# A change to a kernel

A Trainium2 kernel in raw Bass. Each change is traced through the code before it is run; then its result is given, and at the end why.

## The inputs

From the reference program:

~~~python
D_MODEL = 1024
BATCH = 1
SEQ = 1024
DEPTH = 2
DEC_BATCH = 8
DEC_SEQ = 4
PAST_LEN = 8192
PAGE_SIZE = 128
MIX_WIDTH = D_MODEL
MLA_DIM = MIX_WIDTH // 2
RWKV_DIM = MIX_WIDTH // 4
CONV_DIM = MIX_WIDTH - MLA_DIM - RWKV_DIM
MLA_HEADS = 8
MLA_V_DIM = MLA_DIM // MLA_HEADS
MLA_NOPE_DIM = 64
MLA_ROPE_DIM = 32
MLA_Q_RANK = 192
MLA_KV_RANK = 128
ROPE_THETA = 10000.0
ATTN_SCALE = (MLA_NOPE_DIM + MLA_ROPE_DIM) ** -0.5
Q_BLOCK = 128
RWKV_HEAD_DIM = 64
RWKV_HEADS = RWKV_DIM // RWKV_HEAD_DIM
DECAY_LORA = 64
ICLR_LORA = 64
GATE_LORA = 128
GN_EPS = 64e-5
CONV_WIDTH = 3
MLA_PROJ = MLA_Q_RANK + MLA_KV_RANK + MLA_ROPE_DIM
RWKV_PROJ = 3 * RWKV_DIM + DECAY_LORA + ICLR_LORA + GATE_LORA
CONV_PROJ = 3 * CONV_DIM
IN_COLS = MLA_PROJ + RWKV_PROJ + CONV_PROJ
N_GROUPS = 4
EXPERTS_PER_GROUP = 8
N_EXPERTS = N_GROUPS * EXPERTS_PER_GROUP
TOP_K = 2
EXPERT_FF = 256
MOE_BLOCK = 128
ALPHA = (2 * DEPTH) ** 0.25
BETA = (8 * DEPTH) ** -0.25
LN_EPS = 1e-5
RMS_EPS = 1e-6
~~~

The reference program's inputs, by name, type and shape:

~~~text
x_prompt: float32 [1, 1024, 1024]
x_sample: float32 [8, 4, 1024]
cache_ckv: float32 [2, 640, 128, 128]
cache_krope: float32 [2, 640, 128, 32]
state_wkv: float32 [2, 8, 4, 64, 64]
state_shift: float32 [2, 8, 1024]
state_conv: float32 [2, 8, 2, 256]
page_table: int32 [8, 64]
ln_in_g: float32 [1024]
ln_in_b: float32 [1024]
w_in: float32 [2, 1024, 2144]
g_qn: float32 [2, 192]
w_uq: float32 [2, 192, 8, 96]
g_kvn: float32 [2, 128]
w_uk: float32 [2, 128, 8, 64]
w_uv: float32 [2, 128, 8, 64]
mu_shift: float32 [2, 1024]
w0: float32 [2, 256]
w_decay: float32 [2, 64, 256]
a0: float32 [2, 256]
w_iclr: float32 [2, 64, 256]
w_gate_out: float32 [2, 128, 256]
k_k: float32 [2, 256]
k_a: float32 [2, 256]
r_k: float32 [2, 4, 64]
lnx_g: float32 [2, 256]
lnx_b: float32 [2, 256]
conv_w: float32 [2, 3, 256]
w_out: float32 [2, 1024, 1024]
ln1_g: float32 [2, 1024]
ln1_b: float32 [2, 1024]
w_group_router: float32 [2, 1024, 4]
b_group_router: float32 [2, 4]
w_expert_router: float32 [2, 1024, 32]
b_expert_router: float32 [2, 32]
w_exp_gate: float32 [2, 32, 1024, 256]
w_exp_up: float32 [2, 32, 1024, 256]
w_exp_down: float32 [2, 32, 256, 1024]
ln2_g: float32 [2, 1024]
ln2_b: float32 [2, 1024]
~~~

## The kernel

This version passes the check below. Parts that the changes do not touch are left out, as marked.

~~~python
from contextlib import ExitStack
import numpy as np
import concourse.bass as bass
from concourse import mybir
F32 = mybir.dt.float32
I32 = mybir.dt.int32
U32 = mybir.dt.uint32
ACT = mybir.ActivationFunctionType
ALU = mybir.AluOpType
AX = mybir.AxisListType
ds = bass.ds
L, D, P = 2, 1024, 128
SEQ, NB, NT = 1024, 8, 4
NPT = SEQ // P
TILES = NPT + 1
WS = NB * NT
TOK = SEQ + WS
PAGE, NPAGES, POOL = 128, 64, 640
QR, KR, RR = 192, 128, 32
# ... lines 20 to 23 left out
RH = 4
SCALE = (64 + 32) ** -0.5
ALPHA = (2 * L) ** 0.25
NE, FF, BLK = 32, 256, 128
NBLK = -(-TOK * 2 // BLK) - 1 + NE
# ... lines 29 to 33 left out
C_MP, C_MS = 384, 384 + 5 * 128
C_HEAD = C_MS + 5 * 32
C_HSEL = C_HEAD + 128
# ... lines 37 to 47 left out
C_END = C_MH + 1
# ... lines 49 to 51 left out
R_END = 868
# ... lines 53 to 96 left out
class Track:
    START = 256
    def __init__(self, before, stages):
        self.len, self.base, self.steps, at = {}, {}, {}, 0
# ... lines 101 to 107 left out
        self.before = [name for name, _, _ in before]
        self.next = 0
    def at(self, l, stage, i, step):
        k = self.base[stage] + self.steps[stage].index(step) + 1 + self.START
        if stage in self.before:
            return i * self.len[stage] + k if self.len[stage] else k
        return l * self.layer + i * self.len[stage] + (k + self.prologue)
    def begin(self, stage):
        self.stage, self.next = stage, 0
    def mark(self, step):
        assert self.steps[self.stage][self.next] == step, (self.stage, step, self.steps[self.stage][self.next])
        self.next += 1
# ... lines 120 to 130 stand in the diff
    pe_att = ["s0"] + sum([([f"s{h + 1}"] if h + 1 < NH else []) + [f"pt{h}"] + ([f"a{h - 1}"] if h else []) + [f"o{h}"]
                           for h in heads], []) + [f"a{NH - 1}"]
    act_att = sum([[f"p{h}", f"pt{h}", f"o{h}"] for h in heads], [])
    dve_att = ["s0"] + sum([([f"s{h + 1}"] if h + 1 < NH else []) + [f"pt{h}"] for h in heads], []) + ["a"]
    g4 = range(4)
    pe = Track([("init", 1, [])], [
        ("w", 1, ["wc"]), ("mix", NPT, PE_RW + PE_INV + ["u0", "st0", "u1", "st1"] + pe_att + ["mixT"]),
        ("smix", 1, PE_RW + PE_INV + ["u0", "st0"]),
# ... lines 139 to 159 stand in the diff
        def sb(name, shape, dt=F32):
            return ctx.enter_context(nc.sbuf_tensor(name, shape, dt))
        def sem(name):
            return ctx.enter_context(nc.semaphore(name))
        pe_t, act_t, dve_t, pool_t = tracks()
        pe_done, act_done, dve_done, pool_done = sem("pe_done"), sem("act_done"), sem("dve_done"), sem("pool_done")
        consts_in, x_in, ln_in, h_stored = sem("consts_in"), sem("x_in"), sem("ln_in"), sem("h_stored")
        w_in_s, w_out_s, h_in, rows_out, mix_out = sem("w_in_s"), sem("w_out_s"), sem("h_in"), sem("rows_out"), sem("mix_out")
        st_out, pages_in = sem("st_out"), sem("pages_in")
# ... lines 169 to 175 stand in the diff
        ckvs = big[:, 0:64 * KR].rearrange("p (v c) -> p v c", v=64)
        krs = big[:, 8192:8192 + 64 * RR]
        kT = [big[:, 10240 + 512 * b:10752 + 512 * b] for b in range(2)]
        krT4 = [big[:, 11264 + 128 * b:11392 + 128 * b] for b in range(2)]
        pS = big[:, 11520:13568]
        pST = [big[:, 13568 + 512 * b:14080 + 512 * b] for b in range(2)]
        w_out = big[:, 0:8192].rearrange("p (k n) -> p k n", k=8)
# ... lines 183 to 189 stand in the diff
        cst = sb("cst", [P, C_END])
        ident, ones = cst[:, C_ID:C_ID + P], cst[:, C_ONES:C_ONES + P]
        vec, vech = sb("vec", [P, V_END]), sb("vech", [P, 6])
        rows = sb("rows", [P, R_END])
# ... lines 194 to 203 left out
        h_t, hT = sb("h_t", [P, D]), sb("hT", [P, 8, P])
        rowt, ss, tmpr = sb("rowt", [P, MLA]), sb("ss", [P, 4]), sb("tmpr", [P, 256])
        cqT, qlT, qr, qrT = sb("cqT", [P, 2, P]), sb("qlT", [P, 8, P]), sb("qr", [P, 256]), sb("qrT", [RR, 8, P])
        prw = sb("prw", [P, 8 * (P + 1)])
        prv = prw[:, :].rearrange("p (f t) -> p f t", f=8)
        tokm = prw[:, 0:1024].rearrange("p (f t) -> p f t", f=8)
        carry = sb("carry", [P, 8, 1])
        shp = sb("shp", [P, 8, WS])
        xs = hT
        cvp, cvt, cvy = sb("cvp", [P, 2, P + 2]), sb("cvt", [P, 2, P]), sb("cvy", [P, 2, P])
        cvs = sb("cvs", [P, 2 * NB * 6])
        th, sg = sb("th", [64, P]), sb("sg", [P, P])
        tw, ta, lw, l0, l1, e_p, e_n, e_x, kk, kt, bt, at_, rt, t1, t2 = (
# ... lines 217 to 227 left out
        wT, mv, u2, u, yt, yt2 = (sb(n, [P, 256]) for n in "wT mv u2 u yt yt2".split())
        ST = sb("ST", [P, 2, 64])
        stS = sb("stS", [P, NB, 2, 64])
        gn = sb("gn", [P, 16])
# ... lines 232 to 240 left out
        dsel, nsel = sb("dsel", [P, 32]), sb("nsel", [32, 32])
        lg = sb("lg", [P, TILES, 36])
        gates = sb("gates", [P, 2, TILES])
# ... lines 244 to 250 stand in the diff
        pA, pB, pC, pD = (ps[:, 1024 * k:1024 * k + 1024] for k in range(4))
        def v3(t, n, w=P):
            return t[:, 0:n * w].rearrange("p (a b) -> p a b", a=n)
        def bc(t, shape):
            return t.unsqueeze(len(shape) - 1).to_broadcast(shape)
# ... lines 256 to 268 left out
        xd, mixd, ybd, idd = scratch["xd"], scratch["mixd"], scratch["ybd"], scratch["idd"]
        block = ctx.enter_context(nc.Block())
        @block.sync
        def _(sp):
            sp.dma_start(cst[:], a["cst"]).then_inc(consts_in, 16)
# ... lines 274 to 278 left out
            sp.sem_inc(h_stored, 16)
# ... lines 280 to 290 left out
            with sp.Fori(0, L) as l:
# ... lines 292 to 300 left out
                def tile_io(i, n, kind, W):
# ... lines 302 to 310 left out
                    sp.wait_ge(dve_done, dve_t.at(l, kind, i if kind == "mix" else 0, "rows"))
# ... lines 312 to 322 left out
                sp.wait_ge(dve_done, dve_t.at(l, "smix", 0, "idx"))
# ... lines 324 to 327 left out
                sp.dma_start(big[:, 0:8192], a["w_out"][ds(l, 1)].rearrange("l p n -> (l p) n")).then_inc(w_out_s, 16)
# ... lines 329 to 331 left out
                with sp.Fori(0, TILES) as i:
# ... lines 333 to 338 left out
                    sp.dma_start(xd[ds(i * P, P)], o_x).then_inc(x_out, 16)
                sp.dma_start(lnr[:], a["ln2"][ds(l, 1)].to_broadcast([P, 2 * D])).then_inc(w_out_s, 16)
                sp.dma_start(idd[0:CAP], a["zero_ids"]).then_inc(ids_init, 16)
# ... lines 342 to 358 stand in the diff
                    sp.dma_start(y_dram[ds(i * P, P)], c_h).then_inc(h_stored, 16)
            sp.wait_ge(h_stored, 16 * (TILES * (L + 1) + 1))
# ... lines 361 to 363 left out
        def _(pool):
            def rsqrt(x, shape):
                mh = cst[:shape[0], C_MH:C_MH + 1]
                return pool.tensor_tensor(x, x, (bc(mh, shape) if len(shape) == 3 else mh.to_broadcast(shape)), ALU.pow)
            def roots(l, i, kind, W):
                pool_t.begin(kind)
# ... lines 370 to 376 stand in the diff
                pool_t.begin(kind)
                pool.wait_ge(dve_done, dve_t.at(l, kind, i, "v"))
                rsqrt(lnt[:, 2:3], [P, 1]).then_inc(pool_done, pool_t.mark("rstd"))
            pool.sem_inc(pool_done, Track.START)
            with pool.Fori(0, TILES) as i:
                ln_root(0, i, "ln")
            with pool.Fori(0, L) as l:
# ... lines 384 to 386 left out
                with pool.Fori(0, NB) as b:
                    pool.wait_ge(pe_done, pe_t.at(l, "smix", 0, "cv"))
# ... lines 389 to 391 left out
                    pool.sem_inc(pool_holds, 1)
                    for g in range(4):
                        pool.indirect_dma_start(big[:, 2048 * g:2048 * g + 2048], None, a["cache_ckv"],
                                                bass.IndirectOffsetOnAxis(ap=pcur[:, g:g + 1], axis=0)).then_inc(pages_in, 16)
                        pool.indirect_dma_start(krs[:, 512 * g:512 * g + 512], None, a["cache_kr"],
                                                bass.IndirectOffsetOnAxis(ap=pcur[:, g:g + 1], axis=0)).then_inc(pages_in, 16)
                with pool.Fori(0, TILES) as i:
                    ln_root(l, i, "out")
                pool.wait_ge(dve_done, dve_t.at(l, "route", 0, "idx"))
                pool.wait_ge(ids_init, 16 * l + 16)
                pool.sem_inc(pool_holds, 1)
# ... lines 403 to 414 stand in the diff
                    pool.sem_inc(pool_holds, 1)
                    pool.indirect_dma_start(c_a, None, ybd[:], bass.IndirectOffsetOnAxis(ap=gcur[:, 0:1], axis=0)).then_inc(ya_in, 16)
                    pool.indirect_dma_start(c_b, None, ybd[:], bass.IndirectOffsetOnAxis(ap=gcur[:, 1:2], axis=0)).then_inc(ya_in, 16)
                    ln_root(l, i, "comb")
        @block.tensor
        def _(pe):
            def tr(out, in_, w=P):
                return pe.transpose(out, in_, ident[:w, :w])
            def mm(out, lhsT, rhs, start, stop, skip=True):
                return pe.matmul(out, lhsT, rhs, start=start, stop=stop, skip_group_check=skip)
            def hold(needed=True):
                if needed:
                    pe.sem_inc(pe_holds, 1)
            def rwkv_and_projections(l, i, kind, W):
                t = pe_t
                def A(step):
                    return act_t.at(l, kind, i, step)
                def V(step):
                    return dve_t.at(l, kind, i, step)
# ... lines 434 to 441 left out
                m.then_inc(pe_done, t.mark("hT"))
                pe.wait_ge(act_done, A("hT"))
# ... lines 444 to 447 left out
                m.then_inc(pe_done, t.mark("mla"))
# ... lines 449 to 453 left out
                pe.wait_ge(dve_done, V("rows"))
# ... lines 455 to 458 left out
                tr(pA[0:32, 3 * P:3 * P + W], rowt[:W, 320:352], W).then_inc(pe_done, t.mark("mlaT"))
                pe.wait_ge(act_done, A("mlaT"))
# ... lines 461 to 466 left out
                pe.wait_ge(dve_done, V("qr"))
# ... lines 468 to 470 left out
                m.then_inc(pe_done, t.mark("qrT"))
                pe.wait_ge(act_done, A("th"))
                pe.wait_ge(dve_done, V("sg"))
                hold(W < P)
                for f in range(2):
                    mm(pA[:, f * P:f * P + W], wlora[0:64, f * P:f * P + P], th[:, :W], True, True)
                    mm(pA[:, 512 + f * P:512 + f * P + W], wlora[64:128, f * P:f * P + P], xs[64:128, 6, :W], True, True)
                mm(pA[:W, 768:1024], sg[:, :W], wgate[:], True, True).then_inc(pe_done, t.mark("lora"))
                pe.wait_ge(dve_done, V("kk"))
# ... lines 480 to 487 stand in the diff
                for q, src in enumerate((xs[:, 4:6, :], bt, kt, at_)):
                    for f in range(2):
                        tr(pB[:W, (2 * q + f) * P:(2 * q + f + 1) * P], src[:, f, :W])
                for f in range(2):
                    m = mm(pA[:W, 1016 + 2 * f:1018 + 2 * f], t2[:, f, :W], cst[:, C_HSEL:C_HSEL + 2], True, True)
                m.then_inc(pe_done, t.mark("tokm"))
# ... lines 494 to 497 left out
                m.then_inc(pe_done, t.mark("gram"))
                pe.wait_ge(act_done, A("tokm"))
                pe.wait_ge(dve_done, V("gram"))
# ... lines 501 to 503 left out
                m.then_inc(pe_done, t.mark("mv"))
                x, xT = gD, gDT
                for r in range(ROUNDS):
                    if r:
                        pe.wait_ge(act_done, A(f"sq{r - 1}"))
                        pe.wait_ge(dve_done, V(f"sq{r - 1}"))
# ... lines 510 to 514 left out
                    x, xT = (gX, gXT) if r % 2 == 0 else (gD, gDT)
                    pe.wait_ge(act_done, A(f"sq{r}"))
                    pe.wait_ge(dve_done, V(f"sq{r}"))
                    if r:
                        pe.wait_ge(dve_done, V(f"rr{r - 1}"))
# ... lines 520 to 561 left out
            with pe.Fori(0, L) as l:
# ... lines 563 to 569 left out
                with pe.Fori(0, NPT) as i:
                    rwkv_and_projections(l, i, "mix", P)
                    def A(step):
                        return act_t.at(l, "mix", i, step)
                    def V(step):
                        return dve_t.at(l, "mix", i, step)
# ... lines 576 to 647 left out
                with pe.Fori(0, NB) as b:
                    pe_t.begin("satt")
                    n = l * NB + b
                    def A(step):
                        return act_t.at(l, "satt", b, step)
                    def V(step):
                        return dve_t.at(l, "satt", b, step)
# ... lines 655 to 717 left out
                with pe.Fori(0, TILES) as i:
# ... lines 719 to 731 left out
                    m.then_inc(pe_done, pe_t.mark("xT"))
                    pe.wait_ge(act_done, act_t.at(l, "out", i, "xT"))
                    pe.wait_ge(dve_done, dve_t.at(l, "out", i - 1, "lg"))
                    for k in range(8):
                        m = mm(pC[:, 0:36], o_xT[:, k * P:k * P + P], wr[:, k, :], k == 0, k == 7)
                    m.then_inc(pe_done, pe_t.mark("lg"))
                pe_t.begin("route")
# ... lines 739 to 771 stand in the diff
                return act.activation(out, in_, ACT.Copy)
            def rwkv_and_projections(l, i, kind, W):
                t = act_t
                t.begin(kind)
                def Pe(step):
                    return pe_t.at(l, kind, i, step)
                def V(step):
                    return dve_t.at(l, kind, i, step)
                tok = i if kind == "mix" else NPT
                act.wait_ge(pe_done, Pe("hT"))
                cp(hT[:, :, :W], v3(pA, 8)[:, :, :W]).then_inc(act_done, t.mark("hT"))
                act.wait_ge(pe_done, Pe("mla"))
                act.activation(tmpr[:W, 0:QR], pB[:W, 0:QR], ACT.Square, scale=QR ** -0.5, accum_out=ss[:W, 0:1])
                act.activation(sqj[:W, 0:KR], pB[:W, QR:QR + KR], ACT.Square, scale=KR ** -0.5, accum_out=ss[:W, 1:2]).then_inc(act_done, t.mark("ssq"))
                act.wait_ge(pe_done, Pe("rw"))
# ... lines 787 to 791 left out
                cp(prv[:, :, 1:W + 1], v3(pC, 8)[:, :, :W]).then_inc(act_done, t.mark("rwc"))
                act.wait_ge(pe_done, Pe("mlaT"))
# ... lines 794 to 797 left out
                cp(one(kvR[:W, ds(tok, 1), :]), rowt[:W, QR:QR + KR]).then_inc(act_done, t.mark("mlaT"))
                act.wait_ge(pe_done, Pe("q"))
                cp(qlT[:, :, :W], v3(pB, 8)[:, :, :W]).then_inc(act_done, t.mark("q"))
                act.wait_ge(pe_done, Pe("qrT"))
                cp(qrT[:, :, :W], v3(pA, 8)[0:RR, :, :W]).then_inc(act_done, t.mark("qrT"))
                act.wait_ge(dve_done, V("xs"))
# ... lines 804 to 829 left out
            with act.Fori(0, L) as l:
# ... lines 831 to 834 left out
                with act.Fori(0, NPT) as i:
                    rwkv_and_projections(l, i, "mix", P)
                    def Pe(step):
                        return pe_t.at(l, "mix", i, step)
                    def V(step):
                        return dve_t.at(l, "mix", i, step)
# ... lines 841 to 853 left out
                    cp(mixT[:, 0:6, :], v3(pA, 6)).then_inc(act_done, act_t.mark("mixT"))
                rwkv_and_projections(l, 0, "smix", WS)
                with act.Fori(0, NB) as b:
                    act_t.begin("satt")
                    def Pe(step):
                        return pe_t.at(l, "satt", b, step)
                    def V(step):
                        return dve_t.at(l, "satt", b, step)
                    act.wait_ge(pe_done, pe_t.at(l, "satt", b - 1, "pv"))
                    cp(qcur[:].rearrange("p (h t) -> p h t", h=NH), qlT[:, :, ds(NT * b, NT)]).then_inc(act_done, act_t.mark("cur"))
                    for g in range(16):
# ... lines 865 to 867 left out
                        cp(krT4[g % 2], pD[:, 896 * (g % 2):896 * (g % 2) + P]).then_inc(act_done, act_t.mark(name))
                    act.wait_ge(dve_done, V("neg"))
                    act.activation(pS, ps[:, 0:2048], ACT.Exp, bias=sm[:, 2:3], scale=SCALE, accum_out=sm[:, 3:4])
                    act.activation(pn[:], sn[:], ACT.Exp, bias=sm[0:32, 2:3], scale=SCALE, accum_out=sm[0:32, 4:5]).then_inc(act_done, act_t.mark("exp"))
                    act.wait_ge(pe_done, Pe("pnT"))
                    cp(pnT[:], pD[0:32, 736:768]).then_inc(act_done, act_t.mark("pnT"))
                    for g in range(4):
                        act.wait_ge(pe_done, Pe(f"pt{g}"))
                        cp(pST[g % 2], pC[:, 512 * (g % 2):512 * (g % 2) + 512]).then_inc(act_done, act_t.mark(f"pt{g}"))
                act_t.begin("sfin")
                act.wait_ge(pe_done, pe_t.at(l, "sfin", 0, "mixT"))
                cp(mixT[:, 0:6, :WS], v3(pA, 6)[:, :, :WS]).then_inc(act_done, act_t.mark("mixT"))
                with act.Fori(0, TILES) as i:
                    act_t.begin("out")
                    act.wait_ge(pe_done, pe_t.at(l, "out", i, "xT"))
                    cp(o_xT, pA).then_inc(act_done, act_t.mark("xT"))
                act_t.begin("route")
                act.wait_ge(dve_done, dve_t.at(l, "route", 0, "g"))
# ... lines 886 to 908 stand in the diff
                return dve.tensor_tensor(out, x, y, op)
            def layer_norm(l, i, kind, x, out):
# ... lines 911 to 916 left out
                dve.wait_ge(pool_done, pool_t.at(l, kind, i, "rstd"))
# ... lines 918 to 922 left out
            def rwkv_and_projections(l, i, kind, W):
# ... lines 924 to 928 left out
                def Pe(step):
                    return pe_t.at(l, kind, i, step)
                def A(step):
                    return act_t.at(l, kind, i, step)
# ... lines 933 to 939 left out
                dve.tensor_scalar(ss[:W, 2:4], ss[:W, 0:2], 1e-6, None, ALU.add).then_inc(dve_done, t.mark("ssx"))
# ... lines 941 to 990 left out
                tt(mixT[:, 6:8, :W], cvy[:, :, :W], c6[:, 0:2], ALU.mult).then_inc(dve_done, t.mark("conv"))
# ... lines 992 to 1003 left out
                tt(xs[:, :, :W], xs[:, :, :W], cur, ALU.add).then_inc(dve_done, t.mark("xs"))
                dve.wait_ge(act_done, A("th"))
                dve.tensor_scalar(sg[:, :W], sg[:, :W], 0.5, 0.5, ALU.mult, ALU.add).then_inc(dve_done, t.mark("sg"))
# ... lines 1007 to 1009 left out
                tt(t1[:, :, :W], kk[:, :, :W], kk[:, :, :W], ALU.mult).then_inc(dve_done, t.mark("kk"))
                dve.wait_ge(act_done, A("lora"))
# ... lines 1012 to 1020 left out
                    dve.drain()
                    src, k = dst, 2 * k
# ... lines 1023 to 1032 stand in the diff
                tt(bt[:, :, :W], kk[:, :, :W], ta[:, :, :W], ALU.mult)
                dve.drain()
                tt(t1[:, :, :W], t1[:, :, :W], bc(vech[:, 4:6], [P, 2, W]), ALU.add)
                tt(bt[:, :, :W], bt[:, :, :W], e_n[:, :, :W], ALU.mult)
                dve.drain()
                tt(kt[:, :, :W], xk, t1[:, :, :W], ALU.mult)
# ... lines 1039 to 1043 left out
                tt(kt[:, :, :W], kt[:, :, :W], e_n[:, :, :W], ALU.mult).then_inc(dve_done, t.mark("rkv"))
                dve.wait_ge(pe_done, Pe("gram"))
# ... lines 1046 to 1053 left out
                tt(gRT[:W, :, :W], gDT[:W, :, :W], eye, ALU.add).then_inc(dve_done, t.mark("gram"))
                for r in range(ROUNDS):
                    dve.wait_ge(pe_done, Pe(f"sq{r}"))
                    dve.tensor_copy((gXT if r % 2 == 0 else gDT)[:W, :, :W], v3(pC[:, 512:1024], 4)[:W, :, :W]).then_inc(dve_done, t.mark(f"sq{r}"))
                    dve.wait_ge(pe_done, Pe(f"rr{r}"))
                    tt(gR[:W, :, :W], gR[:W, :, :W], v3(pD, 4)[:W, :, :W], ALU.add)
                    tt(gRT[:W, :, :W], gRT[:W, :, :W], v3(pD[:, 512:1024], 4)[:W, :, :W], ALU.add).then_inc(dve_done, t.mark(f"rr{r}"))
                dve.wait_ge(pe_done, Pe("off1"))
                dve.tensor_copy(gDT[:W, :, :W], v3(pC[:, 512:1024], 4)[:W, :, :W]).then_inc(dve_done, t.mark("off1"))
# ... lines 1063 to 1107 left out
            def route(l):
# ... lines 1109 to 1114 left out
                def first(out, vals, best, rev, n):
# ... lines 1116 to 1216 left out
            with dve.Fori(0, L) as l:
# ... lines 1218 to 1227 left out
                    def Pe(step):
                        return pe_t.at(l, "mix", i, step)
                    def A(step):
                        return act_t.at(l, "mix", i, step)
# ... lines 1232 to 1273 left out
                for f in range(2):
                    last = e_p[:, f, :WS].rearrange("p (b t) -> p b t", b=NB)[:, :, NT - 1:NT]
# ... lines 1276 to 1279 left out
                dve.tensor_copy(sm[:, 5:6], ones[:, 0:1]).then_inc(dve_done, dve_t.mark("idx"))
                with dve.Fori(0, NB) as b:
                    dve_t.begin("satt")
                    def Pe(step):
                        return pe_t.at(l, "satt", b, step)
# ... lines 1285 to 1316 left out
                with dve.Fori(0, TILES) as i:
# ... lines 1318 to 1321 left out
                    dve.wait_ge(x_out, 16 * n + 16)
                    dve.wait_ge(w_out_s, 48 * l + 32)
                    dve.scalar_tensor_tensor(o_h, o_h, ALPHA, pB, ALU.mult, ALU.add)
                    dve.drain()
                    layer_norm(l, i, "out", o_h, o_x).then_inc(dve_done, dve_t.mark("x"))
# ... lines 1327 to 1351 stand in the diff
                    dve.wait_ge(xc_in, 16 * n + 16)
                    dve.wait_ge(w_out_s, 48 * l + 48)
# ... lines 1354 to 1360 left out
                    layer_norm(l, i, "comb", c_x, c_h).then_inc(dve_done, dve_t.mark("x"))
def feature_major(v, f):
    return np.moveaxis(v.reshape(v.shape[:-1] + (f, P)), -1, 0)
def layout(I):
    g = {k: np.asarray(v) for k, v in I.items()}
    A = {}
# ... lines 1367 to 1395 left out
    cv = np.zeros((L, P, 2, NB, 6), np.float32)
# ... lines 1397 to 1411 left out
def kernel(**inputs):
# ... lines 1413 to 1418 left out
    scratch = {n: nc.dram_tensor(n, s, t).ap() for n, s, t in
# ... lines 1420 to 1439 left out
~~~

## The check

Each version is built for the chip and then run in the instruction-level simulator with its race detector on. The run must end, and the outputs must be finite and agree with the reference within bounds. A version can fail by a data race, a semaphore race, a deadlock, NaN or inf, wrong values, a read of memory that it has not written, or a refusal by the build. The simulator fills memory that was never written with NaN and refuses most reads of bytes that still belong to an earlier tile.

## Change 1, to the kernel above

~~~diff
--- before.py
+++ after.py
@@ -120,11 +120,11 @@
         return 1
 ROUNDS = 3
 CH = P // 2
-PE_RW = ["hT", "mla", "rw", "cv", "mlaT", "q", "qrT", "lora", "kks", "tokm", "gram", "mv"]
+PE_RW = ["hT", "mla", "rw", "cv", "mlaT", "q", "qrT", "lora", "kks", "kkb", "tokm", "gram", "mv"]
 PE_INV = [x + str(r) for r in range(ROUNDS) for x in ("sq", "rr")] + ["off1", "off2", "off3", "wt"]
 ACT_RW = ["hT", "ssq", "rwc", "mlaT", "q", "qrT", "th", "lora", "exps", "tokm", "mv"]
 ACT_INV = ["sq" + str(r) for r in range(ROUNDS)] + ["off1", "off2", "wt"]
-DVE_RW = ["ssx", "rows", "qr", "conv", "xs", "sg", "kk", "logs", "kkx", "rkv", "gram"]
+DVE_RW = ["ssx", "rows", "qr", "conv", "xs", "sg", "kk", "logs", "kkx", "kkr", "rkv", "gram"]
 DVE_INV = [x + str(r) for r in range(ROUNDS) for x in ("sq", "rr")] + ["off1", "off2", "off3", "wt"]
 def tracks():
     heads = range(NH)
@@ -139,21 +139,22 @@
         ("satt", NB, ["new"] + sum([[f"k{g}a", f"k{g}b", f"k{g}c", f"k{g}d"] for g in g4], []) +
          ["scores", "mrow", "mbc", "pnT"] + [f"pt{g}" for g in g4] + ["pv"]),
         ("sfin", 1, ["a", "mixT"]), ("out", TILES, ["out", "xT", "lg"]), ("route", 1, ["rank"]),
-        ("moe", NBLK, ["xT", "gu", "hT", "dn"]), ("comb", TILES, [])])
+        ("moe0", 1, ["xT0", "-", "--", "gu0", "xT1"]), ("moe", NBLK, ["dn", "hT", "gu", "xT"]), ("moeN", 1, ["dn"]), ("comb", TILES, [])])
     act = Track([("init", 1, [])], [
         ("w", 1, ["wc"]), ("mix", NPT, ACT_RW + ACT_INV + act_att + ["mixT"]), ("smix", 1, ACT_RW + ACT_INV),
         ("satt", NB, ["cur"] + sum([[f"k{g}a", f"k{g}b", f"k{g}c", f"k{g}d"] for g in g4], []) +
          ["exp", "pnT"] + [f"pt{g}" for g in g4]),
         ("sfin", 1, ["mixT"]), ("out", TILES, ["xT"]), ("route", 1, ["e1", "e2"]),
-        ("moe", NBLK, ["xT", "gu", "hT", "dn"]), ("comb", TILES, [])])
+        ("moe0", 1, ["xT0", "gu0", "xT1"]), ("moe", NBLK, ["dn", "hT", "gu", "xT"]), ("moeN", 1, ["dn"]), ("comb", TILES, [])])
     dve = Track([("init", 1, ["zero"]), ("ln", TILES, ["v", "x"])], [
         ("w", 1, ["vec"]), ("mix", NPT, DVE_RW + DVE_INV + ["u0", "st0", "u1", "st1", "hnx", "yn"] + dve_att),
         ("smix", 1, DVE_RW + DVE_INV + ["u0", "st0", "hnx", "yn", "idx"]),
         ("satt", NB, ["cur"] + ["new", "max", "mrow", "neg", "den", "o"]),
         ("sfin", 1, ["a"]), ("out", TILES, ["v", "x", "lg"]), ("route", 1, ["g", "d", "E", "idx"]),
-        ("moe", NBLK, ["idx", "hid", "yb"]), ("comb", TILES, ["idx", "v", "x"])])
+        ("moe0", 1, ["hid0"]), ("moe", NBLK, ["yb", "hid"]), ("moeN", 1, ["yb"]), ("comb", TILES, ["idx", "v", "x"])])
     pool = Track([("ln", TILES, ["rstd"])], [("mix", NPT, ["rstd", "kkn", "hn"]), ("smix", 1, ["rstd", "kkn", "hn"]),
-                                             ("out", TILES, ["rstd"]), ("comb", TILES, ["rstd"])])
+                                             ("out", TILES, ["rstd"]),
+                                             ("moe", NBLK, ["idx"]), ("comb", TILES, ["rstd"])])
     return pe, act, dve, pool
 def build(nc, a, o, scratch):
     with ExitStack() as ctx:
@@ -169,7 +170,7 @@
         mixT_in, hx_in, x_out, ids_init, ids_out, ids_in = (sem("mixT_in"), sem("hx_in"), sem("x_out"), sem("ids_init"),
                                                            sem("ids_out"), sem("ids_in"))
         pe_holds, pool_holds = sem("pe_holds"), sem("pool_holds")
-        xb_in, wgu_in, wdn_in, yb_out = sem("xb_in"), [sem("wgu_in0"), sem("wgu_in1")], [sem("wdn_in0"), sem("wdn_in1")], sem("yb_out")
+        xb_in, wgu_in, wdn_in, yb_out = [sem("xb_in0"), sem("xb_in1")], [sem("wgu_in0"), sem("wgu_in1")], [sem("wdn_in0"), sem("wdn_in1")], sem("yb_out")
         ya_in, xc_in, mix_init, kv_free = sem("ya_in"), sem("xc_in"), sem("mix_init"), sem("kv_free")
         big = sb("big", [P, 8 * COLS])
         w_in = big[:, :].rearrange("p (k n) -> p k n", k=8)
@@ -183,7 +184,8 @@
         o_mixT, o_h, o_x, o_xT = (big[:, 8192 + 1024 * b:9216 + 1024 * b] for b in range(4))
         w_gu = [big[:, 4096 * b:4096 * b + 4096].rearrange("p (k n) -> p k n", k=8) for b in range(2)]
         w_dn = [big[:, 8192 + 2048 * b:10240 + 2048 * b].rearrange("p (k n) -> p k n", k=2) for b in range(2)]
-        xb, xbT, yb = (big[:, 12288 + 1024 * b:13312 + 1024 * b] for b in range(3))
+        xb = [big[:, 12288 + 3840 * b:13312 + 3840 * b] for b in range(2)]
+        xbT, yb = (big[:, 13312 + 1024 * b:14336 + 1024 * b] for b in range(2))
         gt, hid, hidT = (big[:, 15360 + 256 * b:15616 + 256 * b] for b in range(3))
         c_a, c_b, c_x, c_h = (big[:, 1024 * b:1024 + 1024 * b] for b in range(4))
         r_t = [big[:, 288 * b:288 * b + 288] for b in range(12)]
@@ -244,7 +246,7 @@
         pidx, pcur = sb("pidx", [P, 32], I32), sb("pcur", [P, 4], I32)
         tokid = sb("tokid", [P, TILES], I32)
         dsc, dga = sb("dsc", [P, 2 * TILES], I32), sb("dga", [P, 2 * TILES], I32)
-        idall, idcur, gcur = sb("idall", [P, NBLK], I32), sb("idcur", [P, 1], I32), sb("gcur", [P, 2], I32)
+        idall, idcur, gcur = sb("idall", [P, NBLK], I32), sb("idcur", [P, 2], I32), sb("gcur", [P, 2], I32)
         bexp = sb("bexp", [1, NBLK], I32)
         bns, lnt = sb("bns", [P, 2, 6]), sb("lnt", [P, 4])
         ps = ctx.enter_context(nc.psum_tensor("ps", [P, 4096], F32))
@@ -342,17 +344,17 @@
                 sp.wait_ge(ids_out, 16 * 2 * TILES * (l + 1))
                 sp.dma_start(idall[:], idd[0:CAP].rearrange("(b p) a -> p (b a)", p=P), allow_slow_non_contiguous=True).then_inc(ids_in, 16)
                 def weights(b, u):
-                    sp.wait_ge(pe_done, pe_t.at(l, "moe", b - 2, "gu"))
+                    sp.wait_ge(pe_done, pe_t.at(l, "moe", b - 3, "gu"))
                     e = sp.value_load(bexp[0:1, ds(b, 1)], min_val=0, max_val=NE - 1)
                     sp.dma_start(w_gu[u].rearrange("p k n -> p (k n)"), a["w_gu"][ds(l * NE + e, 1)].rearrange("e p n -> (e p) n")).then_inc(wgu_in[u], 16)
-                    sp.wait_ge(pe_done, pe_t.at(l, "moe", b - 2, "dn"))
+                    sp.wait_ge(pe_done, pe_t.at(l, "moe", b - 1, "dn"))
                     sp.dma_start(w_dn[u].rearrange("p k n -> p (k n)"), a["w_dn"][ds(l * NE + e, 1)].rearrange("e p n -> (e p) n")).then_inc(wdn_in[u], 16)
                 with sp.Fori(0, NBLK // 2) as j:
                     for u in range(2):
                         sp.wait_ge(dve_done, dve_t.at(l, "route", 0, "idx"))
                         weights(2 * j + u, u)
                 with sp.Fori(0, TILES) as i:
-                    sp.wait_ge(act_done, act_t.at(l, "moe", NBLK - 1, "dn"))
+                    sp.wait_ge(act_done, act_t.at(l, "moeN", 0, "dn"))
                     sp.wait_ge(dve_done, dve_t.at(l, "comb", i - 1, "x"))
                     sp.dma_start(c_x, xd[ds(i * P, P)]).then_inc(xc_in, 16)
                     sp.wait_ge(dve_done, dve_t.at(l, "comb", i, "x"))
@@ -370,7 +372,7 @@
                 pool.wait_ge(dve_done, dve_t.at(l, kind, i, "ssx"))
                 rsqrt(ss[:W, 2:4], [W, 2]).then_inc(pool_done, pool_t.mark("rstd"))
                 pool.wait_ge(dve_done, dve_t.at(l, kind, i, "kkx"))
-                rsqrt(t1[:, :, :W], [P, 2, W]).then_inc(pool_done, pool_t.mark("kkn"))
+                rsqrt(gn[:W, 0:4], [W, 4]).then_inc(pool_done, pool_t.mark("kkn"))
                 pool.wait_ge(dve_done, dve_t.at(l, kind, i, "hnx"))
                 rsqrt(gn[:W, 8:12], [W, 4]).then_inc(pool_done, pool_t.mark("hn"))
             def ln_root(l, i, kind):
@@ -403,12 +405,17 @@
                 for k in range(2 * TILES):
                     pool.indirect_dma_start(idd[:], bass.IndirectOffsetOnAxis(ap=dsc[:, k:k + 1], axis=0),
                                             tokid[:, k % TILES:k % TILES + 1], None).then_inc(ids_out, 16)
-                with pool.Fori(0, NBLK) as b:
-                    pool.wait_ge(x_out, 16 * TILES * (l + 1) + 16)
-                    pool.wait_ge(dve_done, dve_t.at(l, "moe", b, "idx"))
-                    pool.wait_ge(pe_done, pe_t.at(l, "moe", b - 1, "xT"))
-                    pool.sem_inc(pool_holds, 1)
-                    pool.indirect_dma_start(xb, None, xd[:], bass.IndirectOffsetOnAxis(ap=idcur[:, 0:1], axis=0)).then_inc(xb_in, 16)
+                with pool.Fori(0, NBLK // 2) as j:
+                    for u in range(2):
+                        b = 2 * j + u
+                        pool_t.begin("moe")
+                        pool.wait_ge(ids_in, 16 * l + 16)
+                        pool.wait_ge(x_out, 16 * TILES * (l + 1) + 16)
+                        pool.wait_ge(pe_done, pe_t.at(l, "moe", b - 4, "xT"))
+                        pool.tensor_copy(idcur[:, u:u + 1], idall[:, ds(b, 1)]).then_inc(pool_done, pool_t.mark("idx"))
+                        pool.wait_ge(pool_done, pool_t.at(l, "moe", b, "idx"))
+                        pool.sem_inc(pool_holds, 1)
+                        pool.indirect_dma_start(xb[u], None, xd[:], bass.IndirectOffsetOnAxis(ap=idcur[:, u:u + 1], axis=0)).then_inc(xb_in[u], 16)
                 with pool.Fori(0, TILES) as i:
                     pool.wait_ge(yb_out, 16 * NBLK * (l + 1) + 16)
                     pool.wait_ge(dve_done, dve_t.at(l, "comb", i, "idx"))
@@ -480,8 +487,13 @@
                 pe.wait_ge(act_done, A("lora"))
                 hold(W < P)
                 for f in range(2):
-                    m = mm(pA[:, 256 + f * P:256 + f * P + W], cst[:, C_HEAD:C_HEAD + P], t1[:, f, :W], True, True)
+                    m = mm(pA[:W, 256 + 2 * f:258 + 2 * f], t1[:, f, :W], cst[:, C_HSEL:C_HSEL + 2], True, True)
                 m.then_inc(pe_done, t.mark("kks"))
+                pe.wait_ge(dve_done, V("kkr"))
+                hold(W < P)
+                for f in range(2):
+                    m = tr(pA[:, 256 + f * P:256 + f * P + W], yt[:W, f * P:f * P + P], W)
+                m.then_inc(pe_done, t.mark("kkb"))
                 pe.wait_ge(dve_done, V("rkv"))
                 pe.wait_ge(act_done, A("q"))
                 hold(W < P)
@@ -739,33 +751,62 @@
                 pe.wait_ge(dve_done, dve_t.at(l, "route", 0, "E"))
                 mm(pA[:, 0:288], cst[:, C_LT:C_LT + P], r_t[4], True, True)
                 mm(pA[:, 512:800], ones, r_t[4], True, True).then_inc(pe_done, pe_t.mark("rank"))
-                with pe.Fori(0, NBLK // 2) as j:
-                    for b2 in range(2):
-                        b = 2 * j + b2
-                        pe_t.begin("moe")
-                        n = l * NBLK + b
-                        def A(step, back=0):
-                            return act_t.at(l, "moe", b - back, step)
-                        pe.wait_ge(dve_done, dve_t.at(l, "moe", b, "idx"))
-                        pe.wait_ge(xb_in, 16 * n + 16)
-                        for k in range(8):
-                            m = tr(pA[:, k * P:k * P + P], xb[:, k * P:k * P + P])
-                        m.then_inc(pe_done, pe_t.mark("xT"))
-                        pe.wait_ge(act_done, A("xT"))
-                        pe.wait_ge(wgu_in[b2], (l * (NBLK // 2) + j) * 16 + 16)
-                        for k in range(8):
-                            m = mm(pB[:, 0:512], xbT[:, k * P:k * P + P], w_gu[b2][:, k, :], k == 0, k == 7)
-                        m.then_inc(pe_done, pe_t.mark("gu"))
-                        pe.wait_ge(dve_done, dve_t.at(l, "moe", b, "hid"))
+                def nth(j):
+                    return (l * (NBLK // 2) + j) * 16 + 16
+                def xT(u, j):
+                    pe.wait_ge(xb_in[u], nth(j))
+                    for k in range(8):
+                        m = tr(pA[:, k * P:k * P + P], xb[u][:, k * P:k * P + P])
+                    return m
+                def gu(u, j):
+                    pe.wait_ge(wgu_in[u], nth(j))
+                    for k in range(8):
+                        m = mm(pB[:, 0:512], xbT[:, k * P:k * P + P], w_gu[u][:, k, :], k == 0, k == 7)
+                    return m
+                def dn(u, j, before):
+                    pe.wait_ge(act_done, act_t.at(l, "moe", before, "hT"))
+                    pe.wait_ge(act_done, act_t.at(l, "moe", before, "dn"))
+                    pe.wait_ge(dve_done, dve_t.at(l, "moe", before, "yb"))
+                    pe.wait_ge(wdn_in[u], nth(j))
+                    for q in range(2):
                         for k in range(2):
-                            m = tr(pC[:, k * P:k * P + P], hid[:, k * P:k * P + P])
-                        m.then_inc(pe_done, pe_t.mark("hT"))
-                        pe.wait_ge(act_done, A("hT"))
-                        pe.wait_ge(wdn_in[b2], (l * (NBLK // 2) + j) * 16 + 16)
-                        for q in range(2):
-                            for k in range(2):
-                                m = mm(pD[:, 512 * q:512 * q + 512], hidT[:, k * P:k * P + P], w_dn[b2][:, k, 512 * q:512 * q + 512], k == 0, k == 1)
-                        m.then_inc(pe_done, pe_t.mark("dn"))
+                            m = mm(pD[:, 512 * q:512 * q + 512], hidT[:, k * P:k * P + P], w_dn[u][:, k, 512 * q:512 * q + 512], k == 0, k == 1)
+                    return m
+                pe_t.begin("moe0")
+                xT(0, 0).then_inc(pe_done, pe_t.mark("xT0"))
+                pe.sem_inc(pe_done, pe_t.mark("-") + pe_t.mark("--"))
+                pe.wait_ge(act_done, act_t.at(l, "moe0", 0, "xT0"))
+                gu(0, 0).then_inc(pe_done, pe_t.mark("gu0"))
+                xT(1, 0).then_inc(pe_done, pe_t.mark("xT1"))
+                def cycle(j, u, first=False, last=False):
+                    b, t = 2 * j + u, pe_t
+                    t.begin("moe")
+                    if first and u == 0:
+                        pe.sem_inc(pe_done, t.mark("dn"))
+                    else:
+                        dn(1 - u, j + u - 1, b - 1).then_inc(pe_done, t.mark("dn"))
+                    pe.wait_ge(dve_done, dve_t.at(l, "moe", b - 1, "hid"))
+                    for k in range(2):
+                        m = tr(pC[:, k * P:k * P + P], hid[:, k * P:k * P + P])
+                    m.then_inc(pe_done, t.mark("hT"))
+                    if last and u == 1:
+                        pe.sem_inc(pe_done, t.mark("gu"))
+                    else:
+                        pe.wait_ge(act_done, act_t.at(l, "moe", b - 1, "xT"))
+                        gu(1 - u, j + u).then_inc(pe_done, t.mark("gu"))
+                    if last:
+                        pe.sem_inc(pe_done, t.mark("xT"))
+                    else:
+                        xT(u, j + 1).then_inc(pe_done, t.mark("xT"))
+                for odd in range(2):
+                    cycle(0, odd, first=True)
+                with pe.Fori(1, NBLK // 2 - 1) as j:
+                    for odd in range(2):
+                        cycle(j, odd)
+                for odd in range(2):
+                    cycle(NBLK // 2 - 1, odd, last=True)
+                pe_t.begin("moeN")
+                dn(1, NBLK // 2 - 1, NBLK - 1).then_inc(pe_done, pe_t.mark("dn"))
         @block.scalar
         def _(act):
             def cp(out, in_):
@@ -886,23 +927,55 @@
                 act.activation(r_t[0][:, 0:36], r_t[0][:, 0:36], ACT.Exp).then_inc(act_done, act_t.mark("e1"))
                 act.wait_ge(dve_done, dve_t.at(l, "route", 0, "d"))
                 act.activation(r_t[1][:, 36:45], r_t[1][:, 36:45], ACT.Exp).then_inc(act_done, act_t.mark("e2"))
-                with act.Fori(0, NBLK) as b:
-                    act_t.begin("moe")
-                    n = l * NBLK + b
-                    def Pe(step):
-                        return pe_t.at(l, "moe", b, step)
-                    act.wait_ge(pe_done, Pe("xT"))
-                    cp(xbT, pA).then_inc(act_done, act_t.mark("xT"))
-                    act.wait_ge(pe_done, Pe("gu"))
-                    act.activation(gt, pB[:, 0:256], ACT.Tanh, scale=0.5).then_inc(act_done, act_t.mark("gu"))
-                    act.wait_ge(pe_done, Pe("hT"))
-                    cp(hidT, pC[:, 0:256]).then_inc(act_done, act_t.mark("hT"))
-                    act.wait_ge(pe_done, Pe("dn"))
+                def x_T(stage, b, pe_step, step):
+                    act.wait_ge(pe_done, pe_t.at(l, stage, b, pe_step))
+                    cp(xbT, pA).then_inc(act_done, act_t.mark(step))
+                def tanh_gate(stage, b, pe_step, step):
+                    act.wait_ge(pe_done, pe_t.at(l, stage, b, pe_step))
+                    act.activation(gt, pB[:, 0:256], ACT.Tanh, scale=0.5).then_inc(act_done, act_t.mark(step))
+                def rows_of(stage, b):
+                    n = l * NBLK + b - 1
+                    act.wait_ge(pe_done, pe_t.at(l, stage, b if stage == "moe" else 0, "dn"))
                     act.wait_ge(yb_out, 16 * n + 16)
                     cp(yb[:, 512:1024], pD[:, 512:1024]).then_inc(act_done, act_t.mark("dn"))
-                    act.wait_ge(dve_done, dve_t.at(l, "moe", b, "yb"))
-                    act.wait_ge(act_done, act_t.at(l, "moe", b, "dn"))
-                    act.dma_start(ybd[ds(b * P, P)], yb).then_inc(yb_out, 16)
+                def store(stage, b):
+                    at = b if stage == "moe" else 0
+                    act.wait_ge(dve_done, dve_t.at(l, stage, at, "yb"))
+                    act.wait_ge(act_done, act_t.at(l, stage, at, "dn"))
+                    act.dma_start(ybd[ds((b - 1) * P, P)], yb).then_inc(yb_out, 16)
+                act_t.begin("moe0")
+                x_T("moe0", 0, "xT0", "xT0")
+                tanh_gate("moe0", 0, "gu0", "gu0")
+                x_T("moe0", 0, "xT1", "xT1")
+                def cycle(j, u, first=False, last=False):
+                    b = 2 * j + u
+                    act_t.begin("moe")
+                    if first and u == 0:
+                        act.sem_inc(act_done, act_t.mark("dn"))
+                    else:
+                        rows_of("moe", b)
+                    act.wait_ge(pe_done, pe_t.at(l, "moe", b, "hT"))
+                    cp(hidT, pC[:, 0:256]).then_inc(act_done, act_t.mark("hT"))
+                    if not (first and u == 0):
+                        store("moe", b)
+                    if last and u == 1:
+                        act.sem_inc(act_done, act_t.mark("gu"))
+                    else:
+                        tanh_gate("moe", b, "gu", "gu")
+                    if last:
+                        act.sem_inc(act_done, act_t.mark("xT"))
+                    else:
+                        x_T("moe", b, "xT", "xT")
+                for odd in range(2):
+                    cycle(0, odd, first=True)
+                with act.Fori(1, NBLK // 2 - 1) as j:
+                    for odd in range(2):
+                        cycle(j, odd)
+                for odd in range(2):
+                    cycle(NBLK // 2 - 1, odd, last=True)
+                act_t.begin("moeN")
+                rows_of("moeN", NBLK)
+                store("moeN", NBLK)
         @block.vector
         def _(dve):
             def tt(out, x, y, op):
@@ -1023,10 +1096,12 @@
                 assert src is l1
                 tt(l0[:, :, :W], l1[:, :, :W], lw[:, :, :W], ALU.subtract).then_inc(dve_done, t.mark("logs"))
                 dve.wait_ge(pe_done, Pe("kks"))
+                dve.tensor_scalar(gn[:W, 0:4], pA[:W, 256:260], 1e-24, None, ALU.max).then_inc(dve_done, t.mark("kkx"))
+                dve.wait_ge(pool_done, pool_t.at(l, kind, i, "kkn"))
+                dve.tensor_copy(yt[:W].rearrange("p (h v) -> p h v", h=RH), bc(gn[:W, 0:4], [W, RH, 64])).then_inc(dve_done, t.mark("kkr"))
                 dve.wait_ge(act_done, A("exps"))
-                dve.tensor_scalar(t1[:, :, :W], v3(pA[:, 256:512], 2)[:, :, :W], 1e-24, None, ALU.max).then_inc(dve_done, t.mark("kkx"))
-                dve.wait_ge(pool_done, pool_t.at(l, kind, i, "kkn"))
-                tt(kk[:, :, :W], kk[:, :, :W], t1[:, :, :W], ALU.mult)
+                dve.wait_ge(pe_done, Pe("kkb"))
+                tt(kk[:, :, :W], kk[:, :, :W], v3(pA[:, 256:512], 2)[:, :, :W], ALU.mult)
                 dve.drain()
                 tt(t1[:, :, :W], ta[:, :, :W], pf(V_KA, 2), ALU.mult)
                 dve.scalar_tensor_tensor(at_[:, :, :W], kk[:, :, :W], -1.0, e_x[:, :, :W], ALU.mult, ALU.mult)
@@ -1327,25 +1402,41 @@
                     dve.wait_ge(pe_done, pe_t.at(l, "out", i, "lg"))
                     tt(one(lg[:, ds(i, 1), :]), pC[:, 0:36], rows[:, R_BR:R_BR + 36], ALU.add).then_inc(dve_done, dve_t.mark("lg"))
                 route(l)
-                with dve.Fori(0, NBLK) as b:
+                def hidden(gu_done, step):
+                    dve.wait_ge(act_done, gu_done)
+                    dve.scalar_tensor_tensor(gt, gt, 1.0, pB[:, 0:256], ALU.add, ALU.mult)
+                    dve.drain()
+                    dve.scalar_tensor_tensor(hid, gt, 0.5, pB[:, 256:512], ALU.mult, ALU.mult).then_inc(dve_done, dve_t.mark(step))
+                def rows_of(stage, b):
+                    dve.wait_ge(pe_done, pe_t.at(l, stage, b if stage == "moe" else 0, "dn"))
+                    dve.wait_ge(yb_out, 16 * (l * NBLK + b - 1) + 16)
+                    dve.tensor_copy(yb[:, 0:512], pD[:, 0:512]).then_inc(dve_done, dve_t.mark("yb"))
+                dve_t.begin("moe0")
+                hidden(act_t.at(l, "moe0", 0, "gu0"), "hid0")
+                def cycle(j, u, first=False, last=False):
+                    b = 2 * j + u
                     dve_t.begin("moe")
-                    n = l * NBLK + b
-                    def Pe(step):
-                        return pe_t.at(l, "moe", b, step)
-                    dve.wait_ge(ids_in, 16 * l + 16)
-                    dve.wait_ge(pe_done, pe_t.at(l, "moe", b - 1, "xT"))
-                    dve.tensor_copy(idcur[:], idall[:, ds(b, 1)]).then_inc(dve_done, dve_t.mark("idx"))
-                    dve.wait_ge(act_done, act_t.at(l, "moe", b, "gu"))
-                    dve.scalar_tensor_tensor(gt, gt, 1.0, pB[:, 0:256], ALU.add, ALU.mult)
-                    dve.drain()
-                    dve.scalar_tensor_tensor(hid, gt, 0.5, pB[:, 256:512], ALU.mult, ALU.mult).then_inc(dve_done, dve_t.mark("hid"))
-                    dve.wait_ge(pe_done, Pe("dn"))
-                    dve.wait_ge(yb_out, 16 * n + 16)
-                    dve.tensor_copy(yb[:, 0:512], pD[:, 0:512]).then_inc(dve_done, dve_t.mark("yb"))
+                    if first and u == 0:
+                        dve.sem_inc(dve_done, dve_t.mark("yb"))
+                    else:
+                        rows_of("moe", b)
+                    if last and u == 1:
+                        dve.sem_inc(dve_done, dve_t.mark("hid"))
+                    else:
+                        hidden(act_t.at(l, "moe", b, "gu"), "hid")
+                for odd in range(2):
+                    cycle(0, odd, first=True)
+                with dve.Fori(1, NBLK // 2 - 1) as j:
+                    for odd in range(2):
+                        cycle(j, odd)
+                for odd in range(2):
+                    cycle(NBLK // 2 - 1, odd, last=True)
+                dve_t.begin("moeN")
+                rows_of("moeN", NBLK)
                 with dve.Fori(0, TILES) as i:
                     dve_t.begin("comb")
                     n = l * TILES + i
-                    dve.wait_ge(dve_done, dve_t.at(l, "moe", NBLK - 1, "yb"))
+                    dve.wait_ge(dve_done, dve_t.at(l, "moeN", 0, "yb"))
                     dve.tensor_copy(gcur[:, 0:1], dga[:, ds(i, 1)])
                     dve.tensor_copy(gcur[:, 1:2], dga[:, ds(TILES + i, 1)]).then_inc(dve_done, dve_t.mark("idx"))
                     dve.wait_ge(ya_in, 32 * n + 32)
~~~

### Trace

1. Hunks, in order.
 - Tracks: PE gains `kkb`, DVE gains `kkr`. `moe` splits into `moe0`/`moe`/`moeN`, and Pool gains `moe:idx`.
 - `xb_in` becomes two semaphores.
 - `xb` becomes two buffers, at 12288 and 16128.
 - `idcur` becomes [P,2].
 - SP `weights` waits on `gu` of b-3 and `dn` of b-1, and `c_x` waits on `moeN`.
 - Pool: `rsqrt` moves to `gn[:W, 0:4]`; Pool copies the ids and gathers into `xb[u]`.
 - PE: `kks` shrinks to 4 columns of pA, with new transposes of `yt`; the MoE loop becomes a software pipeline.
 - ACT and DVE MoE loops follow it.
 - DVE: the kk normalisation goes through `gn` and `yt`.

2. Sizes. 2*TOK = 2112, so NBLK = 17 - 1 + 32 = 48, which is even: 24 pairs. The columns are 352 + 1024 + 768 = 2144, so `big` has 17152. `xb[1]` spans 16128..17152 and ends exactly at the edge. `gt`, `hid`, `hidT` end at 16128; `xbT` is 13312..14336 and `yb` 14336..15360. Nothing overlaps. SBUF growth is one int per partition.

3. kks operands. `mm(pA[:W, 256 + 2 * f:258 + 2 * f], t1[:, f, :W], cst[:, C_HSEL:C_HSEL + 2], ...)` has contraction 128, M = W, N = 2, the form `tokm` uses at 1016. f = 1 starts with its own columns; clearing written bits leaves the data of f = 0. DVE reads four columns and takes max with 1e-24 into `gn`. Pool raises SBUF `gn` to its power, which is legal since no PSUM is touched. DVE broadcasts [W,4] to [W,4,64] into `yt`. The transpose of [W,128] gives [128,W], with head 2f + p//64 on each partition, the mapping `C_HEAD` would have produced.

4. Ordering of that path. Does `kkb` overwrite 256:260 early? PE waits `V("kkr")`, which follows the DVE read. DVE multiplies after `Pe("kkb")`, with one PSUM input. `t1` is rewritten after PE read it in `kks`. The old tile's uses of `yt` on PE precede this tile's `kks` in PE order, and DVE waited for that. The `exps` wait moved below the read of pA, but `kks` itself waited for ACT `lora`, and `e_x` is used after the wait. ACT's exps operands are in left-out lines.

5. MoE numbering on PE. Let B be the count before moe's cycle 0. `moe0` gives xT0 = B-4, the two dummies up to B-2, gu0 = B-1, xT1 = B. Cycle b gives dn B+4b+1, hT +2, gu +3, xT +4. Cycle b runs dn of block b-1, hT of b, gu of b+1, xT of b+2.

6. Gather. Block b replaces block b-2 in `xb[u]`, whose transpose is in cycle b-4. For b = 2 the wait is B+4-8 = B-4, xT0. For b = 3 it is B, xT1. For b = 20 it is cycle 16, which transposes block 18. For b = 0 and 1 it falls before moe0, where `x_out` and `ids_in` cover the region. That PE count also proves the old gather landed, so overwriting `idcur[:, u]` is ordered. The Pool copy is followed by a wait on its own `idx`, as consecutive Pool work needs.

7. Weights. `w_gu[u]` for block b waits gu of cycle b-3, which computes block b-2. For b = 2 that is B-1, gu0. `w_dn[u]` waits dn of cycle b-1, block b-2. For b = 0 it is B-3, reached by the dummies after xT0. xT0 depends on the gather, hence on all `x_out`, so overwriting `o_x` at 10240 is covered. For b = 1 it is B+1, the filler of cycle 0. SP cannot block the pipeline: cycle b-1 needs `w_gu` of block b, issued before the `w_dn` wait of block b.

8. Data hazards.
 - `gu` waits act `xT` of b-1; at b = 0 that is ACT's moe base, which is xT1 after three moe0 steps.
 - `hid` of b-1 at b = 0 is hid0.
 - PE xT overwrites pA after that same ACT wait.
 - pB is rewritten only after hT waited for `hid`.
 - ACT overwrites `hidT` in cycle b after PE hT, which follows dn's read of it; the Trainium skill states that matmuls complete in program order.
 - DVE overwrites `hid` after ACT gu, which follows PE gu and hT.
 - dn overwrites pD after act `dn` and dve `yb` of b-1.
 - The banks used by PE, ACT and DVE at one time differ: pA 0-1, pB 2, pC 4, pD 6-7, with ACT taking bank 7 and DVE bank 6.

9. Stores. Block b-1 waits `yb_out` 16n+16 with n = 48l + b - 1; block 0 sees 16 and block 47 is stored by `moeN`. The total stays 48 stores, so Pool's `16 * NBLK * (l + 1) + 16` still holds. `dn(1, 23, 47)` closes PE; comb waits for `moeN` on ACT and DVE.

10. Marks per trip. PE last: cycle 46 skips xT, cycle 47 skips gu and xT, each with a `sem_inc`. ACT fills the same slots, and DVE fills `yb` in cycle 0 and `hid` in cycle 47. Layer totals therefore match the tracks.

11. The fillers themselves. `act.sem_inc(act_done, act_t.mark("dn"))` follows the xT1 copy with no wait, and `pe.sem_inc(pe_done, ...)` follows the xT0 transposes. Can a filler land before the preceding instruction's increment? The Trainium skill's PSUM page warns that a sequencer-only increment may fire while engine work is in flight. If so, PE's `act.xT` wait of cycle 0 could pass before `xbT` is complete, and ACT's xT0 wait early likewise. Whether `sem_inc` here is such an increment or retires in its engine's order is not shown. Existing `sem_inc` lines act on hold semaphores or set starts, so they do not settle it.

12. Correction to step 8's scope: its orders hold provided the done counts rise in program order, which is the point left by step 11.

13. Weighing. Every buffer reuse, count and boundary trip closes on a printed line. The only doubt is the overtaking filler, possible rather than certain, and it would show as a semaphore race. The riskiest new access is the gather into `xb[u]`, closed by `pe_t.at(l, "moe", b - 4, "xT")`. The forecast is a pass, with a semaphore race as the alternative.

Verdict before the run: it passes the check (chance of passing: 62 in 100).

### Result

The version failed with a semaphore race.

~~~text
SemaphoreRace: Activation (I-3416) waits for semaphore $100 pe_done >= 1001, which can be met by PE (I-2608) (incremented it to 1000), PE (I-2623) (incremented it to 1001) and also by PE (I-2608) (incremented it to 1000), PE (I-2624) (incremented it to 1003): on hardware the wait may pass after either.
~~~

## Trying a fix

Step 11 found this overtaking filler. I-2623 is likely the last `xT0` transpose, raising `pe_done` to 1001; I-2624, the double filler, raises 1000 to 1003 without it. Each filler behind an engine increment needs its engine's wait for that count, on PE, ACT and DVE alike.

~~~diff
--- before.py
+++ after.py
@@ -775,4 +775,5 @@
                 pe_t.begin("moe0")
                 xT(0, 0).then_inc(pe_done, pe_t.mark("xT0"))
+                pe.wait_ge(pe_done, pe_t.at(l, "moe0", 0, "xT0"))
                 pe.sem_inc(pe_done, pe_t.mark("-") + pe_t.mark("--"))
                 pe.wait_ge(act_done, act_t.at(l, "moe0", 0, "xT0"))
@@ -783,4 +784,5 @@
                     t.begin("moe")
                     if first and u == 0:
+                        pe.wait_ge(pe_done, t.at(l, "moe0", 0, "xT1"))
                         pe.sem_inc(pe_done, t.mark("dn"))
                     else:
@@ -791,4 +793,5 @@
                     m.then_inc(pe_done, t.mark("hT"))
                     if last and u == 1:
+                        pe.wait_ge(pe_done, t.at(l, "moe", b, "hT"))
                         pe.sem_inc(pe_done, t.mark("gu"))
                     else:
@@ -796,4 +799,5 @@
                         gu(1 - u, j + u).then_inc(pe_done, t.mark("gu"))
                     if last:
+                        pe.wait_ge(pe_done, t.at(l, "moe", b, "gu"))
                         pe.sem_inc(pe_done, t.mark("xT"))
                     else:
@@ -952,4 +956,5 @@
                     act_t.begin("moe")
                     if first and u == 0:
+                        act.wait_ge(act_done, act_t.at(l, "moe0", 0, "xT1"))
                         act.sem_inc(act_done, act_t.mark("dn"))
                     else:
@@ -960,8 +965,10 @@
                         store("moe", b)
                     if last and u == 1:
+                        act.wait_ge(act_done, act_t.at(l, "moe", b, "hT"))
                         act.sem_inc(act_done, act_t.mark("gu"))
                     else:
                         tanh_gate("moe", b, "gu", "gu")
                     if last:
+                        act.wait_ge(act_done, act_t.at(l, "moe", b, "gu"))
                         act.sem_inc(act_done, act_t.mark("xT"))
                     else:
@@ -1418,8 +1425,10 @@
                     dve_t.begin("moe")
                     if first and u == 0:
+                        dve.wait_ge(dve_done, dve_t.at(l, "moe0", 0, "hid0"))
                         dve.sem_inc(dve_done, dve_t.mark("yb"))
                     else:
                         rows_of("moe", b)
                     if last and u == 1:
+                        dve.wait_ge(dve_done, dve_t.at(l, "moe", b, "yb"))
                         dve.sem_inc(dve_done, dve_t.mark("hid"))
                     else:
~~~

Each filler now comes after the increments counted just before it, so no wait can be met by a filler in their place. The waits name counts already issued by the same engine, add no increment, and so change no track and cannot form a cycle. What remains is a fault that the first one hid, such as a hazard with a left-out line around `yt`, `gn` or the early gathers. A pass is more likely. Chance of passing: 82 in 100.

The patched version passed the check.

The run confirms that ordering the fillers is enough to pass; the patched version was not run on a chip. The cause's "raises 1000 to 1003 without it" is false: without `xT0` the double filler gives 1002, and 1003 is the count after both. The patch cures the fault and keeps the pipeline; each engine gives up issuing its filler before the counted step in front completes. The message names the PE double filler only, so the eight other waits are not proven one by one.

## Why change 1 failed

The deciding rule is on the Trainium skill's PSUM page: sequencer-only instructions, "sem ops" among them, wait only for earlier work to be dispatched, while an increment attached to an engine instruction comes at its completion. By that page a chip could be harmed: a stale or partial `xbT`, or a PSUM bank collision between PE and ACT (not run). In the kernel before the change, each printed `moe` step was counted by the engine instruction that did the work.

The trace in hindsight. Step 11 found the place and even named ACT's xT0 wait, then left it: "Whether `sem_inc` here is such an increment or retires in its engine's order is not shown." The page it cited does show it, listing "sem ops" beside the nop as sequencer-only. The arithmetic was also at hand from step 5: with xT0 at B-4, a filler of 2 on B-5 gives B-3, which exceeds the awaited count. Step 13 then ranked the fault as merely possible and forecast a pass, although a checker of alternative increments objects to the possibility itself.

Step 7 is false where it says B-3 is "reached by the dummies after xT0": the dummies alone can reach B-3 before xT0 counts, so SP's wait for `w_dn` of block 0 did not prove xT0 complete. That block's `w_dn` also ends at 10240, so it is block 1's that overwrites `o_x`. Step 7 is also unproved where it reads B-1 as gu0, for `w_gu` of block 2: PE's filler of cycle 0 can raise B-2 to B-1 while gu0 is still in flight. Steps 6 and 8 rest on the same unproved order, which step 12 admits for step 8 alone. In step 6 the gather of block 2 waits for B-4, which the dummies alone also meet, and that of block 3 waits for B, which the filler of cycle 0 can reach from B-1 before xT1 counts. So step 13 is false where it calls the gather into `xb[u]` closed, and where it says that every buffer reuse closes on a printed line. In the patched version PE's own waits for xT0 and xT1 supply the orders named here for the weights of step 7 and the gathers of step 6.

To carry over. When a bare `sem_inc` pads a done counter that engine instructions also increment, check that a wait or an explicit drain proves the previous counted instruction complete before the padding. Otherwise add the padding to the count without that instruction, and without any earlier one still unproved, and see which waits it meets. Such a wait races if that instruction without the padding meets it too and the wait cannot pass without either, unless the padding is ordered after the wait itself.
